# A change to a kernel

A Trainium2 kernel in raw Bass. Each change is traced through the code before it is run; then its result is given, and at the end why.

## The inputs

From the reference program:

~~~python
D_MODEL = 2048
BATCH = 1
SEQ = 256
DEPTH = 1
GRID_W = 64
CTX_LEN = 256
N_MOD = 6
RMS_EPS = 1e-6
RWKV_HEAD = 64
RWKV_DIM = D_MODEL
RWKV_HEADS = RWKV_DIM // RWKV_HEAD
N_DIR = 2
DECAY_LORA = 96
ICLR_LORA = 96
GATE_LORA = 256
LNX_EPS = 64e-5
GMLP_DIM = D_MODEL // 2
CHUNK = 128
GMLP_GROUPS = 8
GMLP_GROUP_CH = GMLP_DIM // GMLP_GROUPS
LN_EPS = 1e-5
D_FF = 5632
OFF_K = RWKV_DIM
OFF_V = 2 * RWKV_DIM
OFF_DEC = 3 * RWKV_DIM
OFF_ICLR = OFF_DEC + N_DIR * DECAY_LORA
OFF_GATE = OFF_ICLR + N_DIR * ICLR_LORA
RWKV_COLS = OFF_GATE + GATE_LORA
OFF_GATES = RWKV_COLS + 2 * GMLP_DIM
IN_COLS = OFF_GATES + 2 * D_MODEL
kernel_name = "hybrid_rwkv7_chunkmlp_convffn_dit_layer"
~~~

The reference program's inputs, by name, type and shape:

~~~text
x: float32 [1, 256, 2048]
c: float32 [1, 2048]
ctx: float32 [1, 256, 2048]
c_ctx: float32 [2048]
w_mod: float32 [1, 2048, 12288]
b_mod: float32 [1, 12288]
g_pre1: float32 [1, 2048]
g_post1: float32 [1, 2048]
g_pre2: float32 [1, 2048]
g_post2: float32 [1, 2048]
w_in: float32 [1, 2048, 12928]
conv_rwkv: float32 [1, 3, 6784]
w0: float32 [1, 2, 2048]
w_decay_up: float32 [1, 2, 96, 2048]
a0: float32 [1, 2, 2048]
w_iclr_up: float32 [1, 2, 96, 2048]
w_gate_up: float32 [1, 256, 2048]
k_k: float32 [1, 2048]
k_a: float32 [1, 2048]
r_k: float32 [1, 32, 64]
lnx_g: float32 [1, 2048]
lnx_b: float32 [1, 2048]
ln_v_g: float32 [1, 1024]
ln_v_b: float32 [1, 1024]
w_spatial: float32 [1, 8, 128, 128]
b_spatial: float32 [1, 8, 128]
w_proj_a: float32 [1, 2048, 2048]
w_proj_b: float32 [1, 1024, 2048]
w_out: float32 [1, 2048, 2048]
w_up: float32 [1, 2048, 11264]
conv_ffn: float32 [1, 3, 3, 11264]
w_down: float32 [1, 5632, 2048]
~~~

## The kernel

This version passes the check below. Parts that the changes do not touch are left out, as marked.

~~~python
from contextlib import ExitStack
import numpy as np
import concourse.bass as bass
from concourse import mybir
F32 = mybir.dt.float32
F32R = mybir.dt.float32r
ALU = mybir.AluOpType
ACT = mybir.ActivationFunctionType
P = 128
D = 2048
KT = D // P
T = 256
TT = 512
HEAD = 64
C = 64
NCH = TT // C
LCH = T // C
PAIRS = D // P
LORA = 96
# ... lines 20 to 24 left out
ROWS = T // GRID
NMOD = 6 * KT
# ... lines 27 to 35 stand in the diff
LN_EPS = 1e-5
KK_MIN = 1e-24
LN_SHIFT = 20
# ... lines 39 to 45 stand in the diff
POOL_COLS = 4 * P
def width(phase, r):
# ... lines 48 to 57 left out
def layer_kernel(nc, io):
    ctx = ExitStack()
    with ctx:
        def sb(name, *shape):
            return ctx.enter_context(nc.sbuf_tensor(name, list(shape), F32))
        def bank(name):
            return ctx.enter_context(nc.psum_tensor(name, [P, 512], F32))
        def sem(name):
            return ctx.enter_context(nc.semaphore(name))
# ... lines 67 to 69 left out
        hT = sb("hT", P, KT, TT)
# ... lines 71 to 74 left out
        ident = sb("ident", P, P)
        ones = sb("ones", P, P)
        blk = sb("blk", P, P)
        score_mask = sb("score_mask", P, 2, P)
        off_mask = sb("off_mask", P, 2, LEVELS, C)
        eye2 = sb("eye2", P, C)
        scan_mask = sb("scan_mask", P, TT)
        modT = sb("modT", P, NMOD, 2)
        bmod = sb("bmod", P, NMOD)
        gains = sb("gains", P, 4, KT)
        scal = sb("scal", P, 8)
# ... lines 86 to 88 left out
        part_sum = sb("part_sum", P, 2)
        params = sb("params", P, PAIRS, NPAR)
        paramx = sb("paramx", P, PAIRS, NPARX)
        par_a = sb("par_a", P, NPARX)
        par_ak = sb("par_ak", P, NPARX)
# ... lines 94 to 100 stand in the diff
        top = [0]
        def view(*shape):
            n = int(np.prod(shape))
# ... lines 104 to 111 left out
        lora_act = view(4, TT)
        gate_act = view(2, T)
        lora_w = view(6, P)
        kx, rx, vx, kkx = view(TT), view(T), view(TT), view(TT)
        eN = [view(TT) for _ in range(2)]
        kk2, kkn = eN[0], eN[1]
        ew = [view(TT) for _ in range(2)]
        ea = [view(TT) for _ in range(2)]
        cumP = [view(TT) for _ in range(2)]
        eIn = [cumP[0], ew[1]]
# ... lines 122 to 124 left out
        kdir = [view(TT) for _ in range(2)]
        X = [view(NCH, 2, C) for _ in range(2)]
        KRn = [view(NCH, 2, C) for _ in range(2)]
# ... lines 128 to 138 left out
        XT = [view(NCH, P) for _ in range(2)]
# ... lines 140 to 143 left out
        mod_sb = arena[:, top[0] - 2 * T:top[0]].rearrange("p (a b) -> p a b", b=P)
# ... lines 145 to 148 left out
        x_sq = arena[:, 8192:8192 + KT * TT].rearrange("p (a b) -> p a b", a=KT)
# ... lines 150 to 179 left out
        cv = [off_flat[:, n * T:(n + 1) * T] for n in range(3)] + [scan_mask[:, 0:T]]
# ... lines 181 to 201 left out
        PB = [bank("PB0"), bank("PB1")]
        CH = [bank("CH0"), bank("CH1")]
        Q = [bank(f"Q{n}") for n in range(4)]
# ... lines 205 to 210 stand in the diff
        dve_step = sem("vector_steps")
        cexp_rdy = sem("exp_c_ready")
        csil_rdy = sem("silu_c_ready")
        par_rdy = sem("parameters_ready")
        mod_cp = sem("mod_partials_copied")
        mod_sum = sem("mod_sums_done")
        half_ld = [sem(f"mod_half{n}_loaded") for n in range(2)]
        mac_rdy = sem("mod_products_added")
        mod_rdy = sem("mod_rows_ready")
        sq_rdy = sem("squares_ready")
        ssq_ps = sem("square_sums_done")
        rstd_rdy = sem("rstd_ready")
        gcol_rdy = sem("column_gains_ready")
        hc_rdy = sem("h_context_ready")
        h_rdy = sem("h_latents_ready")
        lo_mid = sem("lora_centre_tap_done")
        lo_cv = sem("lora_conv_done")
        lo_act = sem("lora_act_ready")
# ... lines 229 to 231 left out
        pb_free = [sem("proj_bank0_free"), sem("proj_bank1_free")]
        cv_mid = sem("conv_centre_tap_done")
        kk0_rdy = sem("kk_raw_ready")
        kksq_rdy = sem("kk_squares_ready")
# ... lines 236 to 241 stand in the diff
        nl_sb = sem("l_rows_masked")
        xt_ps = sem("token_major_done")
# ... lines 244 to 259 left out
        zlc_rdy = sem("inverse_lower_woven")
# ... lines 261 to 319 left out
        K_, R_, W0, A0, SSQ, W1, A1, V_ = range(8)
        SLOT = (K_, R_, V_)
        def item_count(i, n):
            return i * 4 + (n // 2 + 2)
# ... lines 324 to 327 left out
        def seg(v):
            return v.rearrange("p (s t) -> p s t", t=T)
        def chunks(v):
            return v.rearrange("p (c t) -> p c t", t=C)
        class Steps:
# ... lines 333 to 335 left out
            def tick(self, ins):
                ins.then_inc(self.sem, 1)
                self.n += 1
                return self.n
            def need(self, n):
                if n > self.seen:
                    self.eng.wait_ge(self.sem, self.base + n)
                    self.seen = n
# ... lines 344 to 348 left out
            def straight(self):
                self.fixed += self.n
                self.base = self.fixed
                self.n = self.seen = 0
            def leave(self, passes):
                assert self.n == self.per, (self.n, self.per)
# ... lines 355 to 364 stand in the diff
        def walk(v, col, step, b):
            n = [[2 * b, col[1] // (2 * b)], [step, 2]] + ([[1, b]] if b > 1 else [])
# ... lines 367 to 378 left out
        def wide(v, n):
            return v[:, None, :].to_broadcast([P, n, v.shape[-1]])
        def deep(v, n):
            return v[:, :, None].to_broadcast([P, v.shape[-1], n])
        block = ctx.enter_context(nc.Block())
        @block.sync
        def _(sp):
            def load(r, phase, k, i, per, src):
                sp.wait_ge(used[r], i * per + (loads_before(phase)[r] + k + 1))
                n = src.shape[-1] if len(src.shape) == 2 else None
# ... lines 389 to 406 stand in the diff
                sp.dma_start(lora_w[:], io["w_up_lora"][bass.ds(p, 1)].rearrange("a p m n -> (a p) m n")).then_inc(lw_ld, 16)
# ... lines 408 to 413 stand in the diff
                if not (isinstance(i, int) and i == 0 and half < 2):
                    sp.wait_ge(mac_rdy, i * 16 + (2 * half - 2))
                cols = slice(half % 2 * (REG // 2), (half % 2 + 1) * (REG // 2))
                sp.dma_start(ring[:, 3, cols], io["w_mod"][bass.ds(i * 4 + (32 + half // 2), 1)].rearrange("a p n -> (a p) n")[:, cols]
                             ).then_inc(half_ld[half % 2], 16)
            def body(i, more):
                if more == 2:
                    load_head(0, i + 2)
                if more == 0:
                    for r in range(3):
                        load(r, "gv", 0, 0, 0, io["w_v"][r])
                if more >= 1:
                    sp.wait_ge(gb_ps, i + 1)
                    load_lora(i + 1)
                if more == 2:
                    load_head(1, i + 2)
                for half in range(2, 8):
                    load_half(i, half)
                if more == 2:
                    load_head(2, i + 2)
                if more >= 1:
                    load_half(i + 1, 0)
                    load_half(i + 1, 1)
# ... lines 437 to 478 left out
        def _(pe):
            mm = nc.tensor.matmul
            def region(r, phase, k, i, per):
                pe.wait_ge(loaded[r], i * (16 * per) + 16 * (loads_before(phase)[r] + k + 1))
            def tile(r, kt, m=P):
                return ring[:, r, kt * m:(kt + 1) * m]
# ... lines 485 to 489 left out
            pe.sem_inc(pair_done, 1)
            pe.sem_inc(rs_rdy, 1)
            pe.sem_inc(kr_cp, 4)
            pe.sem_inc(yr_free, 1)
            def mod_tile(r, psum, n):
                for q in range(4):
                    last = mm(psum[QUAD * q:QUAD * (q + 1), :], csilp[:, 4 * n + q, :],
                              ring[:, r, q * 4 * P:(q + 1) * 4 * P], start=(n == 0), stop=(n == 3))
                last.then_inc(used[r], 1)
                return last
            def mod_sums(psum):
# ... lines 501 to 547 stand in the diff
                    pe.wait_ge(pb_free[slot % 2], p * 4 + (slot // 2 + 1))
                    region(n, "pair", 0, p, 1)
                cols = T if n == 1 else TT
# ... lines 551 to 554 left out
            def item(p, n):
                if n == W0:
                    pe.wait_ge(lw_ld, p * 16 + 16)
                pe.wait_ge(pb_free[n % 2], p * 4 + (n // 2 + 1))
# ... lines 559 to 575 left out
            def behind_last(k):
                gv_part(0, PB, min(k + 10, 24), min(k + 11, 24))
            def between(p, k):
                if k < 5:
                    item(p, (W0, A0, SSQ, W1, A1)[k])
                else:
                    project(p, 2, k - 5, k - 4)
            def body(i, more):
# ... lines 584 to 642 left out
                for lv in range(LEVELS - 1):
# ... lines 644 to 649 left out
                    pe.wait_ge(zu_rdy, i * LEVELS + lv + 1)
                    pe.wait_ge(nlc_rdy, i * LEVELS + lv + 2)
                    small()
                    for ch in range(NCH):
                        for h in range(2):
                            hr = slice(64 - 64 * h, 128 - 64 * h)
# ... lines 656 to 662 stand in the diff
                            behind_last(k)
                    pe.wait_ge(tu_sb, i * (LEVELS - 1) + lv + 1)
                    pe.wait_ge(zlc_rdy, i * (LEVELS - 1) + lv + 1)
# ... lines 666 to 672 left out
                    if lv < LEVELS - 2:
                        for ch in range(NCH):
                            for h in range(2):
                                hr = slice(64 - 64 * h, 128 - 64 * h)
# ... lines 677 to 686 stand in the diff
                    if more >= 1 and 1 <= s <= 6:
                        project(i + 1, 2, s + 9, s + 10)
                    for d in range(2):
# ... lines 690 to 693 left out
                        for h in range(2):
                            rows, orow = slice(64 * h, 64 * h + 64), slice(64 - 64 * h, 128 - 64 * h)
# ... lines 696 to 726 left out
                    if s >= 4:
                        for d in range(2):
# ... lines 729 to 731 left out
                            for h in range(2):
                                rows = slice(64 * h, 64 * h + 64)
                                mm(Q[2 * d][rows, 0:C], VU[d][:, ch, h], SC[d][h][:, ch, 1], start=True, stop=False)
                        for d in range(2):
                            ch = chunk_at(d, s)
                            for h in range(2):
                                rows = slice(64 * h, 64 * h + 64)
# ... lines 739 to 744 left out
                mm(Q[0][:, 0:T], blk[:, :], ra, start=True, stop=True).then_inc(mean_ps, 1)
# ... lines 746 to 748 left out
                mm(Q[1][:, 0:T], blk[:, :], rb, start=True, stop=True).then_inc(var_ps, 1)
                pe.wait_ge(mac_rdy, i * 16 + 16)
                for n in range(4):
# ... lines 752 to 758 stand in the diff
            project(1, 0)
            project(1, 1, 0, 6)
            for i in range(PAIRS - 2):
# ... lines 762 to 764 left out
            pe.wait_ge(pair_done, PAIRS + 1)
# ... lines 766 to 770 left out
            def with_high(out, r, k, hi, lo, start):
                cols = slice(k * P, (k + 1) * P)
# ... lines 773 to 904 left out
        def _(act):
# ... lines 906 to 909 left out
            def rms(n, out, psum, width):
                act.wait_ge(ssq_ps, n)
                A.need(A.tick(f(out, psum, ACT.Ln, scale=1.0 / D, bias=scal[:, 0:1])))
                f(out, out, ACT.Exp, scale=-0.5).then_inc(rstd_rdy, 1)
# ... lines 914 to 943 stand in the diff
                c = (PK, PR, PV)[n]
                f((kx, rx, vx)[n], PB[SLOT[n] % 2][:, 0:T if n == 1 else TT], ACT.Identity, scale=par[:, c + 1:c + 2]).then_inc(cv_mid, 1)
            def fetch(par, p):
                A.need(A.tick(f(par[:, :], paramx[:, bass.ds(p, 1), :].rearrange("p a b -> p (a b)"), ACT.Copy)))
            def inputs(p):
                act.wait_ge(kk0_rdy, p + 1)
                f(kk2, kkx, ACT.Square).then_inc(kksq_rdy, 1)
# ... lines 951 to 956 stand in the diff
                f(kkn, kkn, ACT.Exp, scale=-0.5, bias=scal[:, 3:4]).then_inc(kkr_rdy, 1)
                for d in range(2):
                    sign = -DECAY_C if d == 0 else DECAY_C
                    act.wait_ge(cum_rdy, p * 2 + d + 1)
                    f(wcn[:, d, :], chunks(cumP[d])[:, :, C - 1], ACT.Exp, scale=-DECAY_C)
                    if d == 1:
                        act.wait_ge(kk_rdy, p + 1)
                    A.need(A.tick(f(eN[d], eIn[d], ACT.Exp, scale=-sign)))
                    f(eIn[d][:, 0:T], eIn[d][:, 0:T], ACT.Exp, scale=sign)
                    f(eEx[d], eEx[d], ACT.Exp, scale=sign).then_inc(exp_rdy, 1)
            fetch(par_a, 0)
            centre(0, 0, par_a)
# ... lines 969 to 975 stand in the diff
                act.wait_ge(pair_done, i + 1)
                if more >= 1:
                    fetch(par_a, i + 1)
                act.wait_ge(vt_ps, i + 1)
                for h in range(2):
                    hr = slice(64 * h, 64 * h + 64)
                    last = f(VU[0][hr, :, h], chunks(CH[0][hr, :]), ACT.Copy)
                last.then_inc(vt_sb, 1)
                act.wait_ge(gb_ps, i + 1)
                act.wait_ge(bonv_rdy, i + 1)
                f(gT, CH[1][:, T:2 * T], ACT.Copy).then_inc(g_rdy, 1)
                for d in range(2):
                    for s in range(2):
                        act.wait_ge(xt_ps, i * 4 + 2 * d + s + 1)
                        f(XT[d][:, 4 * s:4 * s + 4], Q[2 * s + 1][:, :].rearrange("p (c n) -> p c n", c=4),
                          ACT.Copy).then_inc(xt_sb, 1)
                if more >= 1:
                    act.wait_ge(x_rdy, i * 2 + 2)
                    centre(i + 1, 1, par_a)
                    inputs(i + 1)
                for s in range(NCH):
                    act.wait_ge(rhs_ps[1], i * NCH + s + 1)
                    f(rhs_sb[1], CH[1][:, 0:C], ACT.Copy).then_inc(rhs_cp[1], 1)
                    for d in range(2):
                        act.wait_ge(u_ps[d], i * NCH + s + 1)
                        f(VU[d][0:64, chunk_at(d, s), 1], CH[d][0:64, C:2 * C], ACT.Copy, scale=-1.0).then_inc(u_sb[d][1], 1)
                    if s >= 4:
                        for d in range(2):
                            ch = chunk_at(d, s)
                            act.wait_ge(y_ps[d], i * 4 + s - 3)
                            f(yd[d][:, ch * C:(ch + 1) * C], Q[2 * d][:, 0:C], ACT.Copy).then_inc(y_sb[d], 1)
# ... lines 1007 to 1013 stand in the diff
                f(rb, ra, ACT.Square).then_inc(dev2_rdy, 1)
                act.wait_ge(var_ps, i + 1)
                A.need(A.tick(f(rb, Q[1][:, 0:T], ACT.Ln, scale=1.0 / HEAD, bias=scal[:, 2:3])))
                f(rb, rb, ACT.Exp, scale=-0.5).then_inc(rs_rdy, 1)
# ... lines 1018 to 1023 left out
            act.wait_ge(pair_done, PAIRS + 1)
# ... lines 1025 to 1129 left out
            def down_one(i, q, last=False):
                for r in range(4):
                    if r < 2 or not last:
                        k, to = (q, r + 2) if r < 2 else (q + 1, r - 2)
# ... lines 1134 to 1146 left out
        def _(dve):
            V = Steps(dve, dve_step)
            tt, ts, stt = nc.vector.tensor_tensor, nc.vector.tensor_scalar, nc.vector.scalar_tensor_tensor
            def product(r, phase, k, i, per):
                dve.wait_ge(used[r], product_count(r, phase, k, i, per))
            def flow(*ins):
# ... lines 1153 to 1162 stand in the diff
            z = V.tick(nc.vector.memset(csilp[:], 0.0))
            V.need(z)
            tt(csilp[:, :, 0:2], csil[:], cvec[:], ALU.mult).then_inc(csil_rdy, 1)
            def mod_out(psum, at):
                return tt(modT[:, bass.ds(at, 4), :], psum.rearrange("p (a b) -> p a b", a=4),
                          bmod[:, bass.ds(at, 4)][:, :, None].to_broadcast([P, 4, 2]), ALU.add)
# ... lines 1169 to 1194 stand in the diff
            def fetch(par_t, p):
                V.need(V.tick(nc.vector.tensor_copy(par_t[:, :], paramx[:, bass.ds(p, 1), :].rearrange("p a b -> p (a b)"))))
            def outer(p, n, par_t):
                c = (PK, PR, PV)[n]
                dve.wait_ge(cv_mid, cv_count(p, n))
                side_taps(seg((kx, rx, vx)[n]), seg(PB[SLOT[n] % 2][:, 0:T if n == 1 else TT]),
                          [par_t[:, c:c + 1], None, par_t[:, c + 2:c + 3]]).then_inc(pb_free[SLOT[n] % 2], 1)
# ... lines 1202 to 1205 left out
            def times(out, x, y):
                return tt(out, chunks(x), chunks(y), ALU.mult)
            def inputs(p, n):
                if n == 0:
# ... lines 1210 to 1217 stand in the diff
                    ts(kkn, PB[SSQ % 2][:, :], KK_MIN, None, ALU.max).then_inc(pb_free[SSQ % 2], 1)
# ... lines 1219 to 1228 stand in the diff
                    flow(tt(rc, kdir[0][:, 0:T], kdir[1][:, 0:T], ALU.add))
                    stt(rc, rc, par(PRK), rx, ALU.mult, ALU.mult).then_inc(rc_rdy, 1)
                    dve.wait_ge(kkr_rdy, p + 1)
                    tt(kkx, kkx, kkn, ALU.mult).then_inc(kk_rdy, 1)
                if n == 6:
                    dve.wait_ge(kk_rdy, p + 1)
                    V.tick(tt(ea[0], ea[0], kkx, ALU.mult))
                    V.tick(tt(ea[1], ea[1], kkx, ALU.mult))
                    dve.wait_ge(kr_cp, p * 4 + 4)
                if n in (7, 9):
# ... lines 1239 to 1255 stand in the diff
                if q == 0:
                    dve.wait_ge(half_ld[half % 2], i * 64 + 16 * (half // 2 + 1))
                if k == 0:
                    dve.wait_ge(zl_rdy, i * (LEVELS - 1) + 1)
                    ts(mod_acc, w, csilp[:, k, 0:1], None, ALU.mult).then_inc(mac_rdy, 1)
                else:
                    dve.wait_ge(mac_rdy, i * 16 + k)
                    stt(mod_acc, w, csilp[:, k, 0:1], mod_acc, ALU.mult, ALU.add).then_inc(mac_rdy, 1)
            def body(i, more):
                fetch(par_vo, i)
                if more >= 1:
                    fetch(par_v, i + 1)
                dve.wait_ge(exp_rdy, i * 2 + 2)
# ... lines 1269 to 1274 stand in the diff
                        for h in range(2):
                            if s == 0:
# ... lines 1277 to 1285 left out
                    if d == 1:
# ... lines 1287 to 1292 left out
                        tt(by_chunk(woven(ZU2, 1)), plain(wide(eye2[:, :], NCH), 1), by_chunk(plain(TU, 1)), ALU.subtract).then_inc(zu_rdy, 1)
                    dve.wait_ge(nl_ps, i * 2 + d + 1)
                    tt(NL[d], chunks(Q[0][:, :]), wide(score_mask[:, 1 - d, 0:C], NCH), ALU.mult).then_inc(nl_sb, 1)
# ... lines 1296 to 1301 left out
                for lv in range(LEVELS - 1):
                    b = 2 << lv
# ... lines 1304 to 1313 stand in the diff
                    if lv < LEVELS - 2:
# ... lines 1315 to 1325 stand in the diff
                    nxt = chunk_at(1, min(s + 1, NCH - 1))
                    decay = [wc[:, 0, chunk_at(0, s):chunk_at(0, s) + 1], wc[:, 1, nxt:nxt + 1]]
# ... lines 1328 to 1331 left out
                    for d in range(2):
                        dve.wait_ge(u_ps[d], i * NCH + s + 1)
                        ts(VU[d][64:128, chunk_at(d, s), 0], CH[d][64:128, C:2 * C], -1.0, None, ALU.mult).then_inc(u_sb[d][0], 1)
# ... lines 1335 to 1556 left out
        def _(pool):
            def blocks(v, b, odd):
# ... lines 1559 to 1573 stand in the diff
                    nc.gpsimd.tensor_copy(KR[d][:, LCH:NCH, 0], KRn[d][:, LCH:NCH, 0]).then_inc(kr_cp, 1)
                pool.wait_ge(vt_sb, i + 1)
                pool.wait_ge(kr_cp, i * 4 + 8)
                pool.sem_inc(seen, 1)
# ... lines 1578 to 1580 left out
                for d in range(2):
                    pool.wait_ge(nl_sb, i * 2 + d + 1)
                    pool.sem_inc(seen, 1)
                    nc.gpsimd.tensor_copy(blocks(NLc[0], 2, d), blocks(NL[d], 2, d)).then_inc(nlc_rdy, 1)
                for lv in range(LEVELS - 1):
                    if lv:
                        nc.gpsimd.tensor_copy(plain(NLc[lv], 2 << lv), woven(NL2, 2 << lv)).then_inc(nlc_rdy, 1)
                    pool.wait_ge(zl_rdy, i * (LEVELS - 1) + lv + 1)
                    if lv == 0:
# ... lines 1590 to 1600 stand in the diff
                pool.sem_inc(seen, 1)
                nc.gpsimd.tensor_copy(hi_r, lo).then_inc(pool_hi, 1)
                pool.wait_ge(pool_hi, n)
                pool.sem_inc(seen, 1)
                nc.gpsimd.tensor_tensor(lo_r, lo, as_f32(hi_r), ALU.subtract).then_inc(pool_lo, 1)
# ... lines 1606 to 1626 left out
def tiles(w):
    k, n = w.shape
    return w.reshape(k // P, P, n // P, P).transpose(2, 1, 0, 3).reshape(n // P, P, -1)
def columns(v):
    v = v.reshape(v.shape[:-1] + (-1, P))
    return np.moveaxis(v, -1, 0)
def masks():
# ... lines 1634 to 1636 left out
    off = np.zeros((P, 2, LEVELS, C), bool)
    for lv in range(LEVELS):
# ... lines 1639 to 1646 left out
def host_layout(a):
    w = a["w_in"][0]
    rw, off = D, 3 * D
    o_g = off + 4 * LORA
    o_u = o_g + 256
# ... lines 1652 to 1656 left out
    t["w_mod"] = a["w_mod"][0].reshape(4, 4, P, NMOD // 4, 4 * P).transpose(3, 0, 2, 1, 4).reshape(NMOD, P, REG)
    t["bmod"] = columns(a["b_mod"][0])
# ... lines 1659 to 1665 stand in the diff
        up[:, :LORA, d] = a["w_decay_up"][0, d].reshape(LORA, PAIRS, P).transpose(1, 0, 2)
        up[:, :LORA, 2 + d] = a["w_iclr_up"][0, d].reshape(LORA, PAIRS, P).transpose(1, 0, 2)
# ... lines 1668 to 1679 stand in the diff
    t["params"] = np.stack(par, -1)
    t["w_u"] = tiles(w[:, o_u:o_u + G])
# ... lines 1682 to 1689 left out
    cf = a["conv_ffn"][0].reshape(9, 2, FT // 2, 2, P)
    t["conv_ffn"] = cf.transpose(4, 2, 3, 1, 0).reshape(P, FT // 2, 4, 9)
# ... lines 1692 to 1698 stand in the diff
def kernel(**inputs):
    import concourse.bacc as bacc
# ... lines 1701 to 1703 left out
    io = {k: nc.dram_tensor(k + "_dram", v.shape, F32, kind="ExternalInput").ap() for k, v in arrays.items()}
    io["outT"] = nc.dram_tensor("out_dram", (P, KT, T), F32, kind="ExternalOutput").ap()
    io["yr"] = nc.dram_tensor("yr_scratch", (P, KT, T), F32).ap()
# ... lines 1707 to 1710 left out
~~~

## The check

Each version is built for the chip and then run in the instruction-level simulator with its race detector on. The run must end, and the outputs must be finite and agree with the reference within bounds. A version can fail by a data race, a semaphore race, a deadlock, NaN or inf, wrong values, a read of memory that it has not written, or a refusal by the build. The simulator fills memory that was never written with NaN and refuses most reads of bytes that still belong to an earlier tile.

## Change 1, to the kernel above

~~~diff
--- before.py
+++ after.py
@@ -27,9 +27,10 @@
 REG = KT * P
 LEVELS = 6
 DECAY_C = float(np.exp(-0.5))
-NCONST = 14
+NCONST = 6
+NCONST2 = 8
 QUAD = P // 4
-BODY_STEPS = 52
+BODY_STEPS = 38
 ARENA = 32100
 RMS_EPS = 1e-6
 LNX_EPS = 64e-5
@@ -39,7 +40,7 @@
 PK, PR, PV, PW0, PA0, PKK, PKA, PRK, PLG, PLB, PHW0, PHA0, PHKA, POKA = 0, 3, 6, 9, 11, 13, 14, 15, 16, 17, 18, 20, 22, 23
 NPAR = 18
 NPARX = 24
-PHASES = [("mod", (8, 8, 8, 8)), ("lora", (2, 2, 1, 1)), ("pair", (PAIRS, PAIRS, PAIRS, 0)),
+PHASES = [("mod", (8, 8, 8, 8)), ("lora", (2, 1, 1, 1)), ("pair", (PAIRS, PAIRS, PAIRS, 0)),
           ("gv", (2, 2, 2, 2)), ("gu", (2, 2, 2, 2)), ("merge", (KT,) * 4), ("out", (4,) * 4),
           ("up", (FT // 2,) * 4), ("down", (KT,) * 4)]
 SPLIT = {"gu": 0, "merge": GG, "out": GG + 4 * KT, "up": GG + 5 * KT, "down": GG + 5 * KT + 2 * FT}
@@ -94,7 +95,7 @@
         par_v = sb("par_v", P, NPARX)
         par_vk = sb("par_vk", P, NPARX)
         par_vo = sb("par_vo", P, NPARX)
-        conv_lora = sb("conv_lora", P, 6, 3)
+        conv_lora = sb("conv_lora", P, 5, 3)
         rstd = sb("rstd", P, TT)
         gcol = sb("gcol", P, KT, 2)
         woven_sb = sb("woven", P, LEVELS, NCH, C)
@@ -205,6 +206,8 @@
         loaded = [sem(f"region{r}_loaded") for r in range(4)]
         used = [sem(f"region{r}_used") for r in range(4)]
         consts_ld = sem("consts_loaded")
+        consts2_ld = sem("pair_consts_loaded")
+        lora_mv = sem("lora_rows_moved")
         x_ld = sem("x_loaded")
         seen = sem("waits_seen")
         act_step = sem("scalar_steps")
@@ -236,6 +239,9 @@
         kkr_rdy = sem("kk_rsqrt_ready")
         cum_rdy = sem("decay_sums_ready")
         x_rdy = sem("khat_beta_ready")
+        xin_rdy = sem("khat_beta_inputs_ready")
+        ew_rdy = sem("decay_gate_ready")
+        ea_rdy = sem("iclr_and_key_gate_ready")
         sc_ps = sem("scores_done")
         sc_sb = sem("scores_masked")
         nl_ps = sem("l_rows_done")
@@ -355,10 +361,11 @@
                 self.fixed += self.per * passes
                 self.base = self.fixed
                 self.n = self.seen = 0
+        packed = [lora_act[:, 0]] + [XT[0][:, 4 * n:4 * n + 4].rearrange("p c n -> p (c n)") for n in range(2)]
         def lora_cols(n):
-            return TT if n < 4 else T
+            return TT if n < 3 else T
         def lora_tile(n):
-            return lora_act[0:LORA, n] if n < 4 else gate_act[:, n - 4]
+            return packed[n] if n < 3 else gate_act[:, n - 3]
         four = [PB[0], PB[1], CH[0], CH[1]]
         def chunk_at(d, s):
             return (s + 4) % NCH if d == 0 else NCH - 1 - s
@@ -389,18 +396,21 @@
                 p = src.shape[0]
                 sp.dma_start(ring[0:p, r, 0:n], src).then_inc(loaded[r], 16)
             sp.dma_start(cvec[:], io["cvec"]).then_inc(consts_ld, 16)
-            for t, name in ((ident, "ident"), (ones, "ones"), (blk, "blk"), (score_mask, "score_mask"),
-                            (off_mask, "off_mask"), (eye2, "eye2"), (scan_mask, "scan_mask"), (bmod, "bmod"),
-                            (gains, "gains"), (params, "params"), (conv_lora, "conv_lora"), (scal, "scal"),
-                            (part_sum, "part_sum")):
+            for t, name in ((part_sum, "part_sum"), (scal, "scal"), (ones, "ones"), (bmod, "bmod"), (gains, "gains")):
                 sp.dma_start(t[:], io[name]).then_inc(consts_ld, 16)
-            sp.dma_start(hT[:], io["xT_all"]).then_inc(x_ld, 16)
-            with sp.Fori(0, 8) as i:
+            for i in range(8):
                 for r in range(4):
-                    load(r, "mod", 0, i, 1, io["w_mod"][bass.ds(i * 4 + r, 1)].rearrange("a p n -> (a p) n"))
-            for n in range(6):
-                w = io["w_lora"][n] if n < 4 else io["w_gate"][n - 4]
+                    load(r, "mod", 0, i, 1, io["w_mod"][i * 4 + r])
+                if i == 0:
+                    for g in range(4):
+                        sp.dma_start(hT[:, 4 * g:4 * g + 4], io["xT_all"][:, 4 * g:4 * g + 4]).then_inc(x_ld, 16)
+            for n in range(5):
+                w = io["w_lora"][n] if n < 3 else io["w_gate"][n - 3]
                 load(n % 4, "lora", n // 4, 0, 0, w[:, :])
+                if n == 0:
+                    for t, name in ((conv_lora, "conv_lora"), (params, "params"), (scan_mask, "scan_mask"), (ident, "ident"),
+                                    (blk, "blk"), (score_mask, "score_mask"), (off_mask, "off_mask"), (eye2, "eye2")):
+                        sp.dma_start(t[:], io[name]).then_inc(consts2_ld, 16)
             def load_head(n, p):
                 load(n, "pair", 0, p, 1, io["w_rkv"][bass.ds(p * 3 + n, 1)].rearrange("a p n -> (a p) n"))
             def load_lora(p):
@@ -408,6 +418,11 @@
             for n in range(3):
                 load_head(n, 0)
             load_lora(0)
+            sp.wait_ge(lo_act, 2)
+            sp.wait_ge(lo_cv, 3)
+            for to, dst, n, src in ((1, 0, 0, slice(LORA, P)), (1, P - LORA, 1, slice(0, 64)), (2, 0, 1, slice(64, P)),
+                                    (2, 64, 2, slice(0, 32)), (3, 0, 2, slice(32, P))):
+                sp.dma_start(lora_act[dst:dst + src.stop - src.start, to], packed[n][src]).then_inc(lora_mv, 16)
             for n in range(3):
                 load_head(n, 1)
             def load_half(i, half):
@@ -501,47 +516,45 @@
                 for n in range(4):
                     last = mm(psum[:, 2 * n:2 * n + 2], mod_sb[:, n], part_sum[:, :], start=True, stop=True)
                 last.then_inc(mod_sum, 1)
-            def sum_squares(src, n, out):
-                pe.wait_ge(sq_rdy, n)
-                for kt in range(KT):
-                    last = mm(out, ones[:, :], src[:, kt, :], start=(kt == 0), stop=(kt == KT - 1))
-                last.then_inc(ssq_ps, 1)
             pe.wait_ge(consts_ld, 16 * NCONST)
             pe.wait_ge(csil_rdy, 1)
             pe.sem_inc(mod_cp, 1)
             pe.sem_inc(mod_rdy, 1)
             pe.sem_inc(mod_sum, 1)
-            def mod_four(i):
-                pe.wait_ge(mod_cp, i + 1)
-                for r in range(4):
+            def mod_tiles(i, lo, hi):
+                for r in range(lo, hi):
+                    if r == 0:
+                        pe.wait_ge(mod_cp, i)
                     region(r, "mod", 0, i, 1)
-                    mod_tile(r, Q[0], r)
-                pe.sem_inc(seen, 1)
+                    mod_tile(r, Q[i % 2], r)
+            def sums(i):
                 pe.wait_ge(mod_cp, i + 2)
                 pe.wait_ge(mod_rdy, i + 1)
                 mod_sums(Q[2])
-            mod_four(0)
-            mod_four(1)
-            sum_squares(x_sq, 1, Q[1][:, :])
-            with pe.Fori(2, 8) as i:
-                mod_four(i)
-            for n in range(6):
+            for i in range(8):
+                mod_tiles(i, 0, 2)
+                if i:
+                    sums(i - 1)
+                mod_tiles(i, 2, 4)
+                if i == 2:
+                    pe.wait_ge(sq_rdy, 5)
+                    mm(Q[3][:, :], ones[:, :], x_sq[:, 0], start=True, stop=True).then_inc(ssq_ps, 1)
+            for n in range(5):
                 r = n % 4
                 region(r, "lora", n // 4, 0, 0)
                 if n >= 2:
                     pe.wait_ge(lo_cv, n - 1)
-                m = LORA if n < 4 else P
                 for kt in range(KT):
                     if n == 0:
+                        if kt == 4:
+                            sums(7)
                         pe.wait_ge(h_rdy, kt + 1)
                         pe.wait_ge(hc_rdy, kt + 1)
                     cols = lora_cols(n)
-                    last = mm(PB[n % 2][0:m, 0:cols], tile(r, kt, m), hT[:, kt, 0:cols], start=(kt == 0), stop=(kt == KT - 1))
+                    last = mm(PB[(n + 1) % 2][:, 0:cols], tile(r, kt), hT[:, kt, 0:cols], start=(kt == 0), stop=(kt == KT - 1))
                 last.then_inc(used[r], 1)
-            pe.wait_ge(lo_cv, 6)
-            pe.wait_ge(lo_act, 4)
+            pe.wait_ge(lo_cv, 4)
             pe.sem_inc(pb_free[0], 1)
-            pe.sem_inc(pb_free[1], 1)
             def project(p, n, lo=0, hi=KT):
                 slot = SLOT[n]
                 if lo == 0:
@@ -656,7 +669,7 @@
                             last = mm(Q[0][hr, ch * C:(ch + 1) * C], NLc[lv][hr, ch], woven(ZU2[hr, :, ch], b),
                                       start=True, stop=True)
                     last.then_inc(tu_ps, 1)
-                    for k in range(3 * lv + (lv == 0), 3 * lv + 2):
+                    for k in range(3 * lv + (lv == 0), 3 * lv + 3):
                         if more >= 1:
                             between(i + 1, k)
                         else:
@@ -677,10 +690,6 @@
                                 last = mm(Q[2][hr, ch * C:(ch + 1) * C], TU[hr, ch], ZLc[hr, ch],
                                           start=True, stop=True)
                         last.then_inc(zl_ps, 1)
-                    if more >= 1:
-                        between(i + 1, 3 * lv + 2)
-                    else:
-                        behind_last(3 * lv + 2)
                 pe.wait_ge(vt_all, i * 2 + 2)
                 pe.wait_ge(kr_cp, i * 4 + 8)
                 for s in range(NCH):
@@ -752,7 +761,12 @@
                     last = mm(Q[3][:, 2 * n:2 * n + 2], mod_acc[:, n * P:(n + 1) * P], ones[:, 0:2], start=True, stop=True)
                 last.then_inc(mod_sum, 1)
             project(0, 0)
+            pe.wait_ge(lo_cv, 5)
+            pe.sem_inc(pb_free[1], 1)
             project(0, 1)
+            pe.wait_ge(lo_act, 4)
+            pe.wait_ge(lora_mv, 80)
+            pe.wait_ge(consts2_ld, 16 * NCONST2)
             for n in range(W0, V_):
                 item(0, n)
             project(0, 2)
@@ -914,30 +928,45 @@
             act.preload_act_table_set("natural_log_exp_and_others")
             act.wait_ge(consts_ld, 16 * NCONST)
             f(csil[:], cvec[:], ACT.Exp, scale=-1.0).then_inc(cexp_rdy, 1)
-            act.wait_ge(x_ld, 16)
-            f(x_sq, hT[:], ACT.Square).then_inc(sq_rdy, 1)
+            def squares(g):
+                act.wait_ge(x_ld, 16 * g + 16)
+                f(x_sq[:, 4 * g:4 * g + 4], hT[:, 4 * g:4 * g + 4], ACT.Square).then_inc(sq_rdy, 1)
             def mod_copy(i):
                 product(3, "mod", 0, i, 1)
                 act.wait_ge(mod_sum, i + 1)
-                f(mod_sb, Q[0][:, :].rearrange("p (a b) -> p a b", b=P), ACT.Copy).then_inc(mod_cp, 1)
+                f(mod_sb, Q[i % 2][:, :].rearrange("p (a b) -> p a b", b=P), ACT.Copy).then_inc(mod_cp, 1)
+            def context(g):
+                act.wait_ge(gcol_rdy, g + 1)
+                for kt in range(4 * g, 4 * g + 4):
+                    f(hT[:, kt, T:TT], hT[:, kt, T:TT], ACT.Identity, scale=gcol[:, kt, 1:2],
+                      bias=modT[:, kt, 1:2]).then_inc(hc_rdy, 1)
+            squares(0)
+            squares(1)
             mod_copy(0)
+            squares(2)
+            squares(3)
             mod_copy(1)
-            rms(1, rstd[:, :], Q[1][:, :], TT)
-            with act.Fori(2, 8) as i:
+            mod_copy(2)
+            rms(1, rstd[:, :], Q[3][:, :], TT)
+            for i in range(3, 6):
                 mod_copy(i)
-            act.wait_ge(gcol_rdy, 1)
-            for kt in range(KT):
-                f(hT[:, kt, T:TT], hT[:, kt, T:TT], ACT.Identity, scale=gcol[:, kt, 1:2],
-                  bias=modT[:, kt, 1:2]).then_inc(hc_rdy, 1)
-            for n in range(6):
-                m = LORA if n < 4 else P
+            context(0)
+            mod_copy(6)
+            context(1)
+            mod_copy(7)
+            context(2)
+            context(3)
+            act.wait_ge(consts2_ld, 16 * NCONST2)
+            for n in range(5):
                 product(n % 4, "lora", n // 4, 0, 0)
-                f(lora_tile(n), PB[n % 2][0:m, 0:lora_cols(n)], ACT.Identity, scale=conv_lora[0:m, n, 1:2]).then_inc(lo_mid, 1)
-            act.wait_ge(lo_cv, 6)
+                f(lora_tile(n), PB[(n + 1) % 2][:, 0:lora_cols(n)], ACT.Identity, scale=conv_lora[:, n, 1:2]).then_inc(lo_mid, 1)
+                if n == 2:
+                    act.wait_ge(lo_cv, 2)
+                    f(packed[0], packed[0], ACT.Tanh).then_inc(lo_act, 1)
+                    f(packed[1][0:64], packed[1][0:64], ACT.Tanh).then_inc(lo_act, 1)
+            act.wait_ge(lo_cv, 5)
             for n in range(2):
-                f(lora_act[0:LORA, n], lora_act[0:LORA, n], ACT.Tanh).then_inc(lo_act, 1)
-            for n in range(4, 6):
-                f(gate_act[:, n - 4], gate_act[:, n - 4], ACT.Sigmoid).then_inc(lo_act, 1)
+                f(gate_act[:, n], gate_act[:, n], ACT.Sigmoid).then_inc(lo_act, 1)
             act.wait_ge(par_rdy, 1)
             def centre(p, n, par):
                 product(n, "pair", 0, p, 1)
@@ -951,6 +980,12 @@
                 for n, out, c in ((W0, ew[0], PHW0), (A0, ea[0], PHA0), (W1, ew[1], PHW0 + 1), (A1, ea[1], PHA0 + 1)):
                     act.wait_ge(proj_ps, proj_count(p, n))
                     f(out, PB[n % 2][:, :], ACT.Tanh, scale=0.5, bias=par_a[:, c:c + 1]).then_inc(pb_free[n % 2], 1)
+                    act.wait_ge(pb_free[n % 2], item_count(p, n))
+                    if n in (W0, W1):
+                        f(out, out, ACT.Identity, scale=0.5, bias=scal[:, 4:5]).then_inc(ew_rdy, 1)
+                    else:
+                        f(kdir[n == A1], out, ACT.Identity, scale=par_a[:, PHKA:PHKA + 1], bias=par_a[:, POKA:POKA + 1])
+                        f(out, out, ACT.Identity, scale=0.5, bias=scal[:, 4:5]).then_inc(ea_rdy, 1)
                 act.preload_act_table_set("natural_log_exp_and_others")
                 act.wait_ge(pb_free[SSQ % 2], item_count(p, SSQ))
                 A.need(A.tick(f(kkn, kkn, ACT.Ln, scale=float(2 ** LN_SHIFT))))
@@ -969,7 +1004,7 @@
             centre(0, 1, par_a)
             inputs(0)
             centre(0, 2, par_a)
-            act.wait_ge(x_rdy, 2)
+            act.wait_ge(xin_rdy, 2)
             fetch(par_ak, 1)
             centre(1, 0, par_ak)
             def body(i, more):
@@ -1007,7 +1042,7 @@
                     if more >= 1 and s == NCH - 2:
                         centre(i + 1, 2, par_a)
                 if more == 2:
-                    act.wait_ge(x_rdy, i * 2 + 4)
+                    act.wait_ge(xin_rdy, i * 2 + 4)
                     fetch(par_ak, i + 2)
                     centre(i + 2, 0, par_ak)
                 act.wait_ge(dev_rdy, i + 1)
@@ -1153,10 +1188,6 @@
                 for x in ins:
                     V.need(V.tick(x))
             dve.wait_ge(consts_ld, 16 * NCONST)
-            V.tick(nc.vector.tensor_copy(paramx[:, :, 0:NPAR], params[:]))
-            V.tick(ts(paramx[:, :, PHW0:PHW0 + 4], params[:, :, PW0:PW0 + 4], 0.5, None, ALU.mult))
-            V.tick(ts(paramx[:, :, PHKA:PHKA + 1], params[:, :, PKA:PKA + 1], 0.5, None, ALU.mult))
-            ts(paramx[:, :, POKA:POKA + 1], params[:, :, PKA:PKA + 1], -0.5, 1.0, ALU.mult, ALU.add).then_inc(par_rdy, 1)
             dve.wait_ge(cexp_rdy, 1)
             flow(ts(csil[:], csil[:], 1.0, None, ALU.add))
             flow(nc.vector.reciprocal(csil[:], csil[:]))
@@ -1169,26 +1200,43 @@
             def mod_add(i):
                 dve.wait_ge(mod_sum, i + 2)
                 mod_out(Q[2][:, 0:8], i * 4).then_inc(mod_rdy, 1)
+            dve.wait_ge(sq_rdy, 2)
+            flow(tt(x_sq[:, 0:4], x_sq[:, 0:4], x_sq[:, 4:8], ALU.add))
             mod_add(0)
+            for g in (2, 3):
+                dve.wait_ge(sq_rdy, g + 1)
+                flow(tt(x_sq[:, 0:4], x_sq[:, 0:4], x_sq[:, 4 * g:4 * g + 4], ALU.add))
+            flow(tt(x_sq[:, 0:2], x_sq[:, 0:2], x_sq[:, 2:4], ALU.add))
+            tt(x_sq[:, 0], x_sq[:, 0], x_sq[:, 1], ALU.add).then_inc(sq_rdy, 1)
             mod_add(1)
+            mod_add(2)
             dve.wait_ge(rstd_rdy, 1)
-            V.tick(tt(hT[:], hT[:], wide(rstd[:, :], KT), ALU.mult))
-            with dve.Fori(2, 8) as i:
+            for i in range(3, 8):
+                if i < 7:
+                    quarter = slice(4 * i - 12, 4 * i - 8)
+                    V.tick(tt(hT[:, quarter], hT[:, quarter], wide(rstd[:, :], 4), ALU.mult))
                 mod_add(i)
-            dve.wait_ge(mod_rdy, 9)
-            V.need(V.n)
-            stt(gcol[:], modT[:, KT:2 * KT, :], 1.0, deep(gains[:, 0, :], 2), ALU.add, ALU.mult).then_inc(gcol_rdy, 1)
-            dve.wait_ge(gcol_rdy, 1)
-            for kt in range(KT):
-                ts(hT[:, kt, 0:T], hT[:, kt, 0:T], gcol[:, kt, 0:1], modT[:, kt, 0:1], ALU.mult, ALU.add).then_inc(h_rdy, 1)
+                if i >= 4:
+                    g = i - 4
+                    dve.wait_ge(mod_rdy, i + 2)
+                    V.need(V.n)
+                    kts = slice(4 * g, 4 * g + 4)
+                    stt(gcol[:, kts], modT[:, KT + 4 * g:KT + 4 * g + 4, :], 1.0, deep(gains[:, 0, kts], 2), ALU.add, ALU.mult).then_inc(gcol_rdy, 1)
+                    dve.wait_ge(gcol_rdy, g + 1)
+                    for kt in range(4 * g, 4 * g + 4):
+                        ts(hT[:, kt, 0:T], hT[:, kt, 0:T], gcol[:, kt, 0:1], modT[:, kt, 0:1], ALU.mult, ALU.add).then_inc(h_rdy, 1)
             def side_taps(x, psum, w):
                 flow(stt(x[:, :, 1:T], psum[:, :, 0:T - 1], w[0], x[:, :, 1:T], ALU.mult, ALU.add))
                 return stt(x[:, :, 0:T - 1], psum[:, :, 1:T], w[2], x[:, :, 0:T - 1], ALU.mult, ALU.add)
-            for n in range(6):
-                m = LORA if n < 4 else P
+            dve.wait_ge(consts2_ld, 16 * NCONST2)
+            V.tick(nc.vector.tensor_copy(paramx[:, :, 0:NPAR], params[:]))
+            V.tick(ts(paramx[:, :, PHW0:PHW0 + 4], params[:, :, PW0:PW0 + 4], 0.5, None, ALU.mult))
+            V.tick(ts(paramx[:, :, PHKA:PHKA + 1], params[:, :, PKA:PKA + 1], 0.5, None, ALU.mult))
+            ts(paramx[:, :, POKA:POKA + 1], params[:, :, PKA:PKA + 1], -0.5, 1.0, ALU.mult, ALU.add).then_inc(par_rdy, 1)
+            for n in range(5):
                 dve.wait_ge(lo_mid, n + 1)
-                side_taps(seg(lora_tile(n)), seg(PB[n % 2][0:m, 0:lora_cols(n)]),
-                          [conv_lora[0:m, n, k:k + 1] for k in range(3)]).then_inc(lo_cv, 1)
+                side_taps(seg(lora_tile(n)), seg(PB[(n + 1) % 2][:, 0:lora_cols(n)]),
+                          [conv_lora[:, n, k:k + 1] for k in range(3)]).then_inc(lo_cv, 1)
             dve.wait_ge(par_rdy, 1)
             def par(c):
                 return par_v[:, c:c + 1]
@@ -1210,8 +1258,7 @@
                     ts(kkx, kx, par(PKK), None, ALU.mult).then_inc(kk0_rdy, 1)
                 if n in (1, 3):
                     d = n // 2
-                    dve.wait_ge(pb_free[d], item_count(p, (W0, W1)[d]))
-                    flow(ts(ew[d], ew[d], 0.5, 0.5, ALU.mult, ALU.add))
+                    dve.wait_ge(ew_rdy, p * 2 + d + 1)
                     flow(nc.vector.tensor_tensor_scan(cumP[d], scan_mask[:, :], ew[d], 0.0, ALU.mult, ALU.add))
                 if n == 2:
                     dve.wait_ge(proj_ps, proj_count(p, SSQ))
@@ -1219,10 +1266,7 @@
                 if n in (2, 4):
                     d = n // 2 - 1
                     tt(ew[d], cumP[d], ew[d], ALU.subtract).then_inc(cum_rdy, 1)
-                    dve.wait_ge(pb_free[1 - d], item_count(p, (A0, A1)[d]))
-                    m = V.tick(ts(kdir[d], ea[d], par(PHKA), par(POKA), ALU.mult, ALU.add))
-                    V.tick(ts(ea[d], ea[d], 0.5, 0.5, ALU.mult, ALU.add))
-                    V.need(m)
+                    dve.wait_ge(ea_rdy, p * 2 + d + 1)
                     V.tick(tt(kdir[d], kdir[d], kx, ALU.mult))
                 if n == 5:
                     V.need(V.n)
@@ -1239,17 +1283,7 @@
                     d = n // 2 - 3
                     dve.wait_ge(exp_rdy, p * 2 + d + 1)
                     V.tick(times(KRn[d][:, :, 0], kkx, eEx[d]))
-                    V.tick(times(KRn[d][:, 0:LCH, 1], rx, eIn[d][:, 0:T]))
-                if n in (8, 9):
-                    d = n - 8
-                    V.need(V.n)
-                    for h in range(2):
-                        rows = slice(64 * h, 64 * h + 64)
-                        V.tick(times(X[d][rows, :, h], kdir[d][rows, :], eN[d][rows, :]))
-                        last = times(X[d][rows, :, 1 - h], ea[d][rows, :], eN[d][rows, :])
-                        if h == 0:
-                            V.tick(last)
-                    last.then_inc(x_rdy, 1)
+                    times(KRn[d][:, 0:LCH, 1], rx, eIn[d][:, 0:T]).then_inc(xin_rdy, 1)
             def mod_product(i, k):
                 half, q = k // 2, k % 2
                 w = ring[:, 3, (2 * (half % 2) + q) * 4 * P:(2 * (half % 2) + q + 1) * 4 * P]
@@ -1269,6 +1303,8 @@
                 V.tick(nc.vector.tensor_copy(wc[:], wcn[:]))
                 dve.wait_ge(gb_ps, i + 1)
                 tt(bon, CH[1][:, 0:T], vx[:, 0:T], ALU.mult).then_inc(bonv_rdy, 1)
+                if more >= 1:
+                    inputs(i + 1, 0)
                 for d in range(2):
                     for s in range(2):
                         dve.wait_ge(sc_ps, i * 4 + 2 * d + s + 1)
@@ -1304,10 +1340,11 @@
                     dve.wait_ge(tu_ps, i * (LEVELS - 1) + lv + 1)
                     tt(TU, chunks(Q[0][:, :]), wide(off_mask[:, 0, lv + 1, :], NCH), ALU.mult).then_inc(tu_sb, 1)
                     if more >= 1:
-                        inputs(i + 1, 2 * lv)
+                        for n in range(2 * lv + (lv == 0), 2 * lv + 2):
+                            inputs(i + 1, n)
                     elif lv < 4:
-                        mod_product(i, 4 * lv)
-                        mod_product(i, 4 * lv + 1)
+                        for k in range(4 * lv, 4 * lv + 4):
+                            mod_product(i, k)
                     dve.wait_ge(zu_ps, i * (LEVELS - 1) + lv + 1)
                     pair = woven(ZU2, b)
                     tt(pair, pair, plain(chunks(Q[1][:, :]), b), ALU.subtract).then_inc(zu_rdy, 1)
@@ -1315,11 +1352,6 @@
                         dve.wait_ge(zl_ps, i * (LEVELS - 2) + lv + 1)
                         pair = woven(ZL2, b)
                         tt(pair, pair, plain(chunks(Q[2][:, :]), b), ALU.subtract).then_inc(zl_rdy, 1)
-                    if more >= 1:
-                        inputs(i + 1, 2 * lv + 1)
-                    elif lv < 4:
-                        mod_product(i, 4 * lv + 2)
-                        mod_product(i, 4 * lv + 3)
                 for s in range(NCH):
                     dve.wait_ge(rhs_ps[0], i * NCH + s + 1)
                     nc.vector.tensor_copy(rhs_sb[0], CH[0][:, 0:C]).then_inc(rhs_cp[0], 1)
@@ -1559,15 +1591,25 @@
                 return v.rearrange("p c (n two b) -> p c n two b", two=2, b=b)[:, :, :, odd]
             def unit_columns(v, odd):
                 return v.rearrange("p c (n two) -> p c n two", two=2)[:, :, :, odd]
-            pool.wait_ge(consts_ld, 16 * NCONST)
+            pool.wait_ge(consts2_ld, 16 * NCONST2)
             pool.sem_inc(seen, 1)
-            with pool.Fori(0, PAIRS) as i:
+            def khat_beta(p):
+                for d in range(2):
+                    pool.wait_ge(xin_rdy, p * 2 + d + 1)
+                    pool.sem_inc(seen, 1)
+                    for h in range(2):
+                        rows = slice(64 * h, 64 * h + 64)
+                        nc.gpsimd.tensor_tensor(X[d][rows, :, h], chunks(kdir[d][rows, :]), chunks(eN[d][rows, :]), ALU.mult)
+                        last = nc.gpsimd.tensor_tensor(X[d][rows, :, 1 - h], chunks(ea[d][rows, :]), chunks(eN[d][rows, :]), ALU.mult)
+                    last.then_inc(x_rdy, 1)
+                pool.wait_ge(x_rdy, p * 2 + 2)
+            def body(i, more):
                 pool.wait_ge(pair_done, i + 1)
                 pool.sem_inc(seen, 1)
                 for d in range(2):
                     nc.gpsimd.tensor_copy(unit_columns(ZU[d], d), unit_columns(wide(eye2[:, :], NCH), d)).then_inc(eye_rdy, 1)
                     nc.gpsimd.tensor_copy(unit_columns(ZL[d], 1 - d), unit_columns(wide(eye2[:, :], NCH), 1 - d)).then_inc(eye_rdy, 1)
-                pool.wait_ge(x_rdy, i * 2 + 2)
+                pool.wait_ge(xin_rdy, i * 2 + 2)
                 pool.sem_inc(seen, 1)
                 for d in range(2):
                     nc.gpsimd.tensor_copy(KR[d][:, 0:LCH], KRn[d][:, 0:LCH]).then_inc(kr_cp, 1)
@@ -1590,11 +1632,18 @@
                         pool.wait_ge(eye_rdy, i * 4 + 4)
                     pool.sem_inc(seen, 1)
                     nc.gpsimd.tensor_copy(plain(ZLc, 2 << lv), woven(ZL2, 2 << lv)).then_inc(zlc_rdy, 1)
+                if more:
+                    pool.wait_ge(zlc_rdy, i * (LEVELS - 1) + (LEVELS - 1))
+                    khat_beta(i + 1)
                 pool.wait_ge(pair_done, i + 2)
                 pool.sem_inc(seen, 1)
                 pool.dma_start(io["yr"][:, bass.ds(i, 1), :].rearrange("p a b -> p (a b)"), yr_out).then_inc(yr_stored, 16)
                 pool.wait_ge(yr_stored, i * 16 + 16)
                 pool.sem_inc(yr_free, 1)
+            khat_beta(0)
+            with pool.Fori(0, PAIRS - 1) as i:
+                body(i, True)
+            body(PAIRS - 1, False)
             def split(ready, count, lo, hi_r, lo_r, i, n):
                 lo, hi_r, lo_r = (one(v, i) for v in (lo, hi_r, lo_r))
                 pool.wait_ge(ready, count)
@@ -1659,7 +1708,7 @@
     t["gains"] = np.stack([columns(a[n][0]) for n in ("g_pre1", "g_post1", "g_pre2", "g_post2")], 1)
     rkv = np.stack([tiles(w[:, rw:2 * rw]), tiles(w[:, 0:rw]), tiles(w[:, 2 * rw:3 * rw])], 1)
     t["w_rkv"] = rkv.reshape(3 * PAIRS, P, REG)
-    t["w_lora"] = w[:, off:o_g].reshape(KT, P, 4, LORA).transpose(2, 1, 0, 3).reshape(4, P, -1)
+    t["w_lora"] = tiles(w[:, off:o_g])
     t["w_gate"] = tiles(w[:, o_g:o_u])
     up = np.zeros((PAIRS, P, 6, P), w.dtype)
     for d in range(2):
@@ -1668,12 +1717,7 @@
         up[:, :, 4 + d] = a["w_gate_up"][0, d * P:(d + 1) * P].reshape(P, PAIRS, P).transpose(1, 0, 2)
     t["w_up_lora"] = up
     cv = a["conv_rwkv"][0]
-    cl = np.zeros((P, 6, 3), w.dtype)
-    for n in range(4):
-        cl[:LORA, n] = cv[:, off + n * LORA:off + (n + 1) * LORA].T
-    for n in range(2):
-        cl[:, 4 + n] = cv[:, o_g + n * P:o_g + (n + 1) * P].T
-    t["conv_lora"] = cl
+    t["conv_lora"] = columns(cv[:, off:o_u]).transpose(0, 2, 1)
     par = [columns(cv[k, o:o + rw]) for o in (rw, 0, 2 * rw) for k in range(3)]
     par += [columns(a[n][0, d]) for n in ("w0", "a0") for d in range(2)]
     par += [columns(a[n][0].reshape(-1)) for n in ("k_k", "k_a", "r_k", "lnx_g", "lnx_b")]
@@ -1692,7 +1736,7 @@
     dn = a["w_down"][0].reshape(4, FT // 4, P, KT, P)
     t["w_down"] = dn.transpose(3, 0, 2, 1, 4).reshape(4 * KT, P, -1)
     scal = np.zeros((P, 8))
-    scal[:, :4] = [RMS_EPS, LN_EPS, LNX_EPS, 0.5 * LN_SHIFT * np.log(2.0)]
+    scal[:, :5] = [RMS_EPS, LN_EPS, LNX_EPS, 0.5 * LN_SHIFT * np.log(2.0), 0.5]
     t["scal"] = scal
     t.update(masks())
     return {k: np.ascontiguousarray(v, dtype=np.float32) for k, v in t.items()}
~~~

### Trace

1. The diff in order.
- Constants: NCONST 6, NCONST2 8, BODY_STEPS 38, lora phase (2,1,1,1).
- conv_lora becomes five groups. New semaphores: consts2_ld, lora_mv, xin_rdy, ew_rdy, ea_rdy.
- packed lives in lora_act[:,0] and XT[0].
- Sync: constants in two groups, hT in four DMAs on x_ld, five lora loads, five row-move DMAs.
- TensorE: mod tiles alternate Q[0]/Q[1], square sums go to Q[3], lora banks swap to PB[(n+1)%2], fillers merge, new waits stand around project(0,1).
- ScalarE: squares and context by quarter, Tanh on packed rows, gate affine work.
- VectorE: folds squares, scales hT by quarters, loses the X products, issues inputs earlier.
- Pool: khat_beta, peeled last pair.
- Host: lora tiles, conv_lora, scal[:,4]=0.5.

2. Constant counts. The first group is cvec plus part_sum, scal, ones, bmod, gains: 6 DMAs, total 96. The second has 8 names, total 128. Every printed wait on either asks for the full total, so no prefix is trusted. TensorE uses ones and part_sum early; ident and blk follow `pe.wait_ge(consts2_ld, 16 * NCONST2)`. VectorE takes params and conv_lora after the second wait. Closed.

3. BODY_STEPS. Ticks removed per body: two flows on ew (2), two ticks per d on kdir/ea (4), three per d in the X products (6), one per d on the second KRn product (2). That is 14, and 52 − 14 = 38. The assert in leave holds.

4. Mod pipeline. With PE's sem_inc, mod_cp starts at 1. Trip 0 waits for 0 and trip 1 for 1; trip 2 waits for 2, so copy 0 has freed Q[0]; trip 7 waits for 7, so copy 5 has freed Q[1]. sums(i) waits mod_cp i+2, which is copy i. mod_copy(i) waits mod_sum i+1, meaning sums(i−1) has read mod_sb. Can context(0) and sums(7) block each other? context(0) needs gcol_rdy 1, hence mod_add(4), hence sums(4), issued in TensorE trip 5. At n=0, kt=0..3 need only group 0; sums(7) then needs copy 7, which follows context(1), hence sums(5). No cycle. Q[2] lies in another bank than the open PB[1] group.

5. Norm quarters. Scaling of quarter g comes at i=g+3, gcol at i=g+4 after `V.need(V.n)`. modT column KT+4g equals i*4 for i=g+4. For g=3: i=7, columns 28..31, quarter 12:16 scaled at i=6. Right. sq_rdy gets four ScalarE increments; VectorE waits for 4 before producing its fifth, and TensorE waits for 5, so that value has only one meaning.

6. hT loading. `for g in range(4): sp.dma_start(hT[:, 4 * g:4 * g + 4], io["xT_all"][:, 4 * g:4 * g + 4]).then_inc(x_ld, 16)` issues four DMAs with no wait between. The consumer is `act.wait_ge(x_ld, 16 * g + 16)`: thresholds 16, 32, 48, 64. Does 16 prove that g=0 landed? Each DMA contributes up to sixteen separate engine completions. If engines 0..14 finish g=0 and one of them also finishes g=1, x_ld reads 16 while engine 15 still owes partitions of g=0. The Trainium skill (DMA page, why a semaphore rises by 16) states precisely this: with two DMAs in flight on one semaphore, the wait can pass before the earlier one has fully landed, and queue order does not repair it. squares(0) then reads hT[:,0:4] behind a wait that other DMAs' increments can meet. Thresholds 16, 32 and 48 are open; only 64 is a full total. Does another wait close it? squares(0) follows consts_ld and csil on ScalarE only; neither depends on hT. The mod loads between the constants and hT are on other semaphores. Before this diff, x_ld had one DMA and one wait of 16. The finding stands.

7. Do other semaphores share this form? loaded[r] is gated per load by used[r], so one is in flight. half_ld keeps two semaphores for alternate halves, gated by mac_rdy. lora_mv is waited at 80 = 5·16, the full total. x_ld is alone in having prefix waits.

8. Lora rows. Decay columns 0..191 are packed[0] and packed[1][0:64], exactly the Tanh ranges. Moves: packed[0][96:128] to slot 1 rows 0..31; packed[1][0:64] to rows 32..95; packed[1][64:128] to slot 2 rows 0..63; packed[2][0:32] to rows 64..95; packed[2][32:128] to slot 3 rows 0..95. All 96-row slots fill. SP waits lo_act 2 and lo_cv 3, so sources are final. Banks: n=3 ends in PB[0] (lo_cv 4 frees it), n=4 in PB[1] (lo_cv 5). XT[0] is rewritten only after xt_ps, itself behind TensorE's lora_mv wait.

9. Gates on ScalarE. Tanh increments pb_free, then the wait for item_count covers read-after-write: W0 of pair 0 gives 3 = initial 1 + K + W0; A0 gives 3 likewise. kdir is written before ea's in-place pass, and ea_rdy sits on the later instruction. VectorE waits p*2+d+1. `act.wait_ge(x_rdy, i * 2 + 2)` still precedes inputs(i+1), so Pool has read the old kdir and eN.

10. Pool products. xin_rdy follows the ea product and the exp wait on VectorE. Operands are all SBUF, legal for Pool. X of pair i+1 is written after xin_rdy (i+1), itself after kr_cp i*4+8 and the level loop, beyond the score matmuls. Pool waits zlc_rdy first and then needs only VectorE progress, so no cycle shows. Layout lines for the arena are left out, so unseen aliases remain unjudged.

11. Weighing. Counts, banks, row moves and handshakes close. The one open access is squares(g) behind x_ld prefixes: the value may be reached by increments of different DMAs. That is a property of the code on every schedule, and it is met near the start, before any later data effect. The forecast is a semaphore race on x_ld.

Verdict before the run: it fails with a semaphore race (chance of passing: 13 in 100).

### Result

The version failed with a semaphore race.

~~~text
SemaphoreRace: Activation (I-14141) waits for semaphore $111 x_loaded >= 16, which can be met by SP (I-74) (incremented it to 16) and also by SP (I-77) (incremented it to 64): on hardware the wait may pass after either.
~~~

## Trying a fix

Step 6 found this fault. Its threshold 16 is the Activation wait I-14141 on $111 x_loaded, in squares(0); SP's I-74 and I-77 are the first and fourth hT loads, whose unordered increments share that semaphore. Each quarter needs its own semaphore. Step 7 rightly finds no other partial-total wait.

~~~diff
--- before.py
+++ after.py
@@ -210,4 +210,5 @@
         lora_mv = sem("lora_rows_moved")
         x_ld = sem("x_loaded")
+        xq_ld = [x_ld] + [sem(f"x_quarter{n}_loaded") for n in range(1, 4)]
         seen = sem("waits_seen")
         act_step = sem("scalar_steps")
@@ -404,5 +405,5 @@
                 if i == 0:
                     for g in range(4):
-                        sp.dma_start(hT[:, 4 * g:4 * g + 4], io["xT_all"][:, 4 * g:4 * g + 4]).then_inc(x_ld, 16)
+                        sp.dma_start(hT[:, 4 * g:4 * g + 4], io["xT_all"][:, 4 * g:4 * g + 4]).then_inc(xq_ld[g], 16)
             for n in range(5):
                 w = io["w_lora"][n] if n < 3 else io["w_gate"][n - 3]
@@ -930,5 +931,5 @@
             f(csil[:], cvec[:], ACT.Exp, scale=-1.0).then_inc(cexp_rdy, 1)
             def squares(g):
-                act.wait_ge(x_ld, 16 * g + 16)
+                act.wait_ge(xq_ld[g], 16)
                 f(x_sq[:, 4 * g:4 * g + 4], hT[:, 4 * g:4 * g + 4], ACT.Square).then_inc(sq_rdy, 1)
             def mod_copy(i):
~~~

Each quarter's wait for 16 can now be met only by its own DMA, so later quarters cannot release squares(g). The four loads still need no wait between them, and x_ld ends at 16 as before the change. Three more semaphores must fit, which is likely. The larger risk is a second fault in the moved Pool products, the packed rows or the arena's left-out aliases, hidden until now by the early stop. Chance of passing: 66 in 100.

The patched version passed the check.

The run confirms that the wait on each quarter is now met by its own load alone; the patched version was not run on a chip. The patch cures the fault: all four loads still go out with no wait between them, and no added order or lost overlap comes with it. It costs three more semaphores, which the build accepted. The pass also found none of the second faults that the forecast feared.

## Why change 1 failed

The rule, from the Trainium skill's DMA page, is that a DMA's 16 is made of separate completions of up to 16 engines. While several DMAs share one semaphore, a value of 16 can therefore include increments of later ones while part of the first is still in flight. Before the change, one DMA loaded all of `hT` and one wait asked for its full 16.

A chip can be harmed: the same page records stale partitions on trn2 when two DMAs in flight shared a semaphore. Here `squares(0)` could square bytes not yet landed (not run).

The trace in hindsight. The forecast was right, and step 6 decided it. Step 7's contrast holds too: `lora_mv` is waited at 80 = 5·16. Recounted: 52 − 14 = 38 steps, six and eight constants, mod copies and row moves as stated.

Step 10 has a false clause: it puts `xin_rdy` of pair i+1 after the level loop, but VectorE issues inputs 7 and 9 inside that loop, at lv = 3 and 4. Only Pool's products come after Pool's own level loop, and the step's conclusion about the score matmuls stands. Step 10's layout rests on left-out lines. The pass of the patched version, which differs only in the semaphores of the `hT` loads, settles for the simulator the doubts over Pool, banks and row moves.

To carry over. When one load is split into several DMAs with no wait between them, check whether any wait uses a partial total of a shared semaphore; the full total, or one semaphore per DMA, shows that a given piece has landed.
